# A change to a kernel

A Trainium2 kernel in Tile. Each change is traced through the code before it is run; then its result is given, and at the end why.

## The inputs

From the reference program:

~~~python
D_MODEL = 1024
BATCH = 1
SEQ = 1024
DEPTH = 1
GRID_W = 64
CTX_LEN = 256
N_HEADS = 8
QK_NOPE_DIM = 64
QK_ROPE_DIM = 32
V_HEAD_DIM = 64
QK_DIM = QK_NOPE_DIM + QK_ROPE_DIM
Q_LORA_RANK = 384
KV_LORA_RANK = 256
ROPE_BASE = 10000.0
Q_BLOCK = 128
LRU_WIDTH = 1280
LRU_BLOCKS = 10
LRU_BLOCK_W = LRU_WIDTH // LRU_BLOCKS
LRU_CONV_W = 4
LRU_C = 8.0
FFN_DIM = 2816
FFN_CONV_W = 3
EPS = 1e-6
OFF_KV = Q_LORA_RANK
OFF_KR = OFF_KV + KV_LORA_RANK
OFF_XB = OFF_KR + QK_ROPE_DIM
OFF_YB = OFF_XB + LRU_WIDTH
OFF_G = OFF_YB + LRU_WIDTH
IN_DIM = OFF_G + 2 * D_MODEL
kernel_name = "hybrid_mla_rglru_convffn_dit_block"
~~~

The reference program's inputs, by name, type and shape:

~~~text
x: float32 [1, 1024, 1024]
c: float32 [1, 1024]
ctx: float32 [1, 256, 1024]
c_ctx: float32 [1024]
w_mod: float32 [1, 1024, 6144]
b_mod: float32 [1, 6144]
norm1_g: float32 [1, 1024]
w_in: float32 [1, 1024, 5280]
b_gate: float32 [1, 2048]
q_norm_g: float32 [1, 384]
kv_norm_g: float32 [1, 256]
w_uq: float32 [1, 384, 768]
w_ukv: float32 [1, 256, 1024]
w_o_attn: float32 [1, 512, 1024]
lru_conv_w: float32 [1, 4, 1280]
lru_conv_b: float32 [1, 1280]
lru_w_a: float32 [1, 2, 10, 128, 128]
lru_b_a: float32 [1, 2, 1280]
lru_w_x: float32 [1, 2, 10, 128, 128]
lru_b_x: float32 [1, 2, 1280]
lru_lambda: float32 [1, 2, 1280]
w_o_lru: float32 [1, 1280, 1024]
w_out: float32 [1, 1024, 1024]
norm2_g: float32 [1, 1024]
w_up: float32 [1, 1024, 5632]
ffn_conv_w: float32 [1, 3, 2816]
ffn_conv_b: float32 [1, 2816]
w_down: float32 [1, 2816, 1024]
final_g: float32 [1024]
~~~

## The kernel

This version passes the check below. Parts that the changes do not touch are left out, as marked.

~~~python
from contextlib import ExitStack
from functools import partial
from itertools import islice
import numpy as np
import concourse.bass as bass
import concourse.tile as tile
from concourse import bass_isa, mybir
from concourse.masks import make_identity
F32 = mybir.dt.float32
F32R = mybir.dt.float32r
AF = mybir.ActivationFunctionType
OP = mybir.AluOpType
PSUM = bass.MemoryType.PSUM
RED = bass_isa.ReduceOp
P = 128
D = 1024
T = 1024
# ... lines 18 to 27 left out
NB = W // P
F = 2816
NF = F // P
# ... lines 31 to 34 left out
class Plan:
    def __init__(self):
        self.steps = {}
    def add(self, name, engine, cost, after, step=None):
        self.steps[name] = engine, cost, after, step
    def run(self):
        steps = self.steps
        users = {n: [] for n in steps}
        for n, (_, _, after, _) in steps.items():
            for m in after:
                users[m].append(n)
        left = {}
# ... lines 47 to 67 left out
        for step in order:
# ... lines 69 to 77 left out
_VOFF = {}
# ... lines 79 to 83 left out
class Block:
# ... lines 85 to 95 left out
    def fetch(self, src, n=D, pin=False):
        raw = self.wp.tile([P, D], F32, tag="wraw", bufs=3, name=self.name("wraw"))
        i = self.nc.sync.dma_start(raw[:, :n], src)
        if pin:
            self.tc.keep_in_program_order(i)
        return raw
# ... lines 102 to 117 left out
    def product(self, outs, wts, nk, before=lambda k: None):
# ... lines 119 to 125 left out
    def vec(self, key, j=0):
        o, _ = _VOFF[key]
        return self.vecs[:, o + j:o + j + 1]
    def run(self):
# ... lines 130 to 139 left out
        self.x2_d = [dt([P, D], f"x2d{n}") for n in range(T // P)]
# ... lines 141 to 144 left out
        with ExitStack() as ctx:
# ... lines 146 to 159 left out
            with pool("h", side="right") as hp:
                self.big = lambda n, dt=F32R: hp.tile([P, T], dt, tag="big", bufs=2 * NB, name=n)
# ... lines 162 to 190 left out
    def start(self):
# ... lines 192 to 200 left out
        with self.pool("st", side="right") as sp:
# ... lines 202 to 232 left out
            last = []
            counts = dict(w=0, k=0, x=0)
            for step in ORDER:
                what = step if step in "wk" else "x"
# ... lines 237 to 241 left out
                last = [name]
# ... lines 243 to 256 left out
            def square(g, h):
                pin(nc.scalar.activation(sq[g][h], x[g][:, 4 * h:4 * h + 4, :], AF.Square))
# ... lines 259 to 339 left out
    def rowscale(self, pool, xt, junk):
        nc = self.nc
        ss = pool.tile([P, 1], F32, tag="ss", bufs=4, name=self.name("ss"))
        nc.scalar.activation(junk, xt, AF.Square, accum_out=ss)
        sd = pool.tile([P, 1], F32, tag="sd", bufs=4, name=self.name("sd"))
        nc.scalar.activation(sd, ss, AF.Sqrt, bias=self.eps, scale=1.0 / D)
        r = pool.tile([P, 1], F32, tag="rs", bufs=4, name=self.name("rs"))
        nc.vector.reciprocal(r, sd)
        return r
# ... lines 349 to 367 left out
        nc.scalar.activation(hi, ps, AF.Copy, scale=g)
# ... lines 369 to 513 left out
    def lru(self):
# ... lines 515 to 540 left out
        with self.pool("lru") as sp, tc.manual_schedule(engines={mybir.EngineType.PE, mybir.EngineType.Activation,
# ... lines 542 to 555 left out
            def fetch():
                if todo:
                    m = todo.pop(0)
                    raws.append(self.fetch(a["wz"][m]) if m >= 0 else
                                self.fetch(a["wg"][-1 - m].rearrange("p a b -> p (a b)"), 4 * P))
# ... lines 561 to 571 left out
            def merge_gate(m):
                st = self.merge_gate(m, *ready.pop(0))
                prepare()
                nc.gpsimd.dma_start(self.gl_d[m], st)
            def conv(b, ps):
# ... lines 577 to 585 left out
                nc.scalar.activation(xh, xc, AF.Copy)
                return xc, xh, xl
            def gate(b, d, x, w, xh, xl):
                pg = pp.tile([P, 3 * 512], F32, tag="z", bufs=2, name=self.name("g"))
                outs = [(pg[:, c0:c0 + n], lambda k, p, c0=c0, n=n: (xh if p == 0 else xl)[:, c0:c0 + n]) for c0, n in SEGS]
                self.product(outs, lambda k, p: w[p][:, 2 * d + x, :], 1)
                t = T5(("ta", "tb")[x], "gate", bufs=2)
                nc.scalar.activation(t, pg[:, :A], AF.Sigmoid, bias=self.vec(("ba", "bx")[x], 2 * b + d))
                return t
            class Chain:
# ... lines 596 to 602 left out
                def less(c):
# ... lines 604 to 606 left out
                    nc.vector.scalar_tensor_tensor(s, s, 2.0, s, op0=OP.subtract, op1=OP.mult)
                def root(c):
                    nc.scalar.activation(c.s, c.s, AF.Sqrt, scale=-1.0)
                def scan(c):
                    av, u, s = c.r, c.u, c.s
                    nc.vector.tensor_tensor(u, u, s, op=OP.mult)
                    cs, ls = slice(T, A), slice(0, T)
# ... lines 614 to 621 left out
            def out(b, gy):
                so = sp.tile([P, 2, T], F32R, tag="lo", bufs=1, name=self.name("lruo"))
                self.split(gy, so[:, 0, :], so[:, 1, :])
                nc.gpsimd.dma_start(self.lru_d[b], so.bitcast(F32))
            def gate_weights(b):
                w = [sp.tile([P, 4, P], F32R, tag=t, bufs=1, name=self.name(t)) for t in ("ghi", "glo")]
                self.split(raws.pop(0)[:, :4 * P], *[t.rearrange("p a b -> p (a b)") for t in w])
                fetch()
                return w
            for _ in range(3):
                fetch()
            prepare()
            prepare()
            gy, chains = None, []
            for b in range(NB + 1):
# ... lines 637 to 641 left out
                for c in chains:
                    c.exp()
                for c in chains:
# ... lines 645 to 647 left out
                if not new:
                    merge_gate(next(rest))
                    for c in chains:
                        c.root()
                for c in chains[:1]:
                    c.scan()
                if new:
                    xc, xh, xl = conv(b, ps)
                    nc.vector.tensor_tensor(xl, xc, xh.bitcast(F32), op=OP.subtract)
                for c in chains[1:]:
# ... lines 658 to 665 left out
                for m in islice(rest, 1):
                    merge_gate(m)
                if chains:
                    gated(old, chains[0].s, chains[1].s)
                if not new:
                    out(b - 1, old)
                for _ in range(3):
# ... lines 673 to 678 left out
                if chains:
                    out(b - 1, old)
                chains = [Chain(b, d, t[2 * d], t[2 * d + 1]) for d in range(2)]
                for c in chains:
# ... lines 683 to 685 left out
            for _ in late:
                pass
    def attention(self):
# ... lines 689 to 695 left out
        halves = (slice(0, 512), slice(512, T))
# ... lines 697 to 699 left out
        class Unit:
            pass
        def keys(h):
            kt = sp.tile([QK + 1, 2, A], F32R, tag="k", bufs=2, name=f"k{h}")
            for c0, n in SEGS:
                cols = slice(c0, c0 + n)
# ... lines 706 to 708 left out
        def values(h):
            for b in range(NT // 2):
                vt = sp.tile([P, 2, P], F32R, tag="v", bufs=8, name=f"v{h}_{b}")
# ... lines 712 to 719 left out
        def unit(i):
# ... lines 721 to 723 left out
            r.own, r.oth = slice(64 * r.e, 64 * r.e + 64), slice(64 - 64 * r.e, 128 - 64 * r.e)
            r.cols = halves[r.c]
            r.k, r.v = kv[r.h]
            r.q = qs.pop(i)
# ... lines 728 to 731 left out
        def peak(r, x):
            ps = bank(f"x{r.i}_{x}")
# ... lines 734 to 748 left out
        def peak_row(r):
# ... lines 750 to 753 left out
            nc.scalar.activation(r.q[QK:, 0, :], ps[QK:QK + 1, :], AF.Copy)
        def score(r, b):
            s = r.s[b] = bank(f"s{r.i}_{b}")
# ... lines 757 to 760 left out
        def weight(r, b):
            r.p[b] = sp.tile([P, QC], F32, tag="p", bufs=4, name=f"p{r.i}_{b}")
            nc.scalar.activation(r.p[b], r.s.pop(b), AF.Exp, scale=SCALE)
            r.ph[b] = sp.tile([P, QC], F32R, tag="ph", bufs=4, name=f"ph{r.i}_{b}")
            nc.scalar.activation(r.ph[b], r.p[b], AF.Copy)
        def lower(r, b):
            r.pl[b] = sp.tile([P, QC], F32R, tag="pl", bufs=4, name=f"pl{r.i}_{b}")
            nc.vector.tensor_tensor(r.pl[b], r.p[b], r.ph[b].bitcast(F32), op=OP.subtract)
        def add(r, b):
            if b == 0:
                return
            if b == 1:
                r.acc = sp.tile([P, QC], F32, tag="acc", bufs=2, name=f"acc{r.i}")
            nc.gpsimd.tensor_tensor(r.acc, r.p[0] if b == 1 else r.acc, r.p[b], op=OP.add)
        def value(r, b):
            if b == 0:
                r.o = pp.tile([P, QC], F32, tag="o", bufs=1, name=f"o{r.i}")
            for n, pt in enumerate((r.ph, r.pl)):
                nc.tensor.matmul(r.o, r.v[b // 2][:, b % 2, :], pt.pop(b), start=(b == 0 and n == 0), stop=(b == NT - 1 and n == 1))
# ... lines 780 to 782 left out
        def total_row(r):
            nc.scalar.activation(r.acc[0:1], total(r, bank(f"sum{r.i}"))[0:1], AF.Copy)
# ... lines 785 to 787 left out
        def out_a(r):
# ... lines 789 to 791 left out
            nc.scalar.activation(r.ao, r.o[r.oth], AF.Copy)
        def out_b(r):
            nc.vector.tensor_tensor(r.ao, r.o[r.own], r.ao, op=OP.add)
        def invert(h, c0, c1):
            spread = lambda d: d[:, c0:c1].rearrange("o (p q) -> (o p) q", p=P)
            rs = sp.tile([P, T // P], F32, tag="rs", bufs=2, name=f"rs{h}_{c0}")[:, :(c1 - c0) // P]
            nc.sync.dma_start(rs, spread(self.sum_d[h]))
            late.append(lambda: nc.vector.reciprocal(rs, rs))
            def back():
# ... lines 801 to 803 left out
                rows = slice(VD * (h % 2), VD * (h % 2 + 1))
# ... lines 805 to 809 left out
        def between(j):
            x, n = ao[j], inv[j]
            for cols in halves:
                normal(j, slice(0, P), cols, nc.gpsimd)
                yield
            for cols in halves:
                nc.scalar.activation(n[:, cols].bitcast(F32R), x[:, cols], AF.Copy)
                yield
                nc.vector.tensor_tensor(x[:, cols].bitcast(F32R), x[:, cols], n[:, cols], op=OP.subtract)
                yield
            for p, t in enumerate((n, x)):
                nc.sync.dma_start(self.at_d[j][:, p, :], t)
            yield
        self.at = [None] * 4
        def outputs_load():
            for j in range(3):
                self.at[j] = [self.big(f"at{j}_{p}") for p in range(2)]
                for p in range(2):
                    nc.sync.dma_start(self.at[j][p].bitcast(F32), self.at_d[j][:, p])
            self.at[3] = [self.big(f"at3_{p}") for p in range(2)]
        def parts_of(rows, cols):
            x, (hi, lo) = ao[3][rows, cols], [t[rows, cols] for t in self.at[3]]
            nc.scalar.activation(hi, x, AF.Copy)
            nc.vector.tensor_tensor(lo, x, hi.bitcast(F32), op=OP.subtract)
# ... lines 834 to 853 left out
        def project_f(m, j):
            if m < KT:
                raws[m, j] = self.fetch(a["wol"][m][:, 5 * P * j:5 * P * (j + 1)], 5 * P)
        def project_w(m, j):
            parts[m, j] = self._load_w(None, 5 * P, raws.pop((m, j)))
            project_f(m + 1, j)
        def project(u):
# ... lines 861 to 866 left out
            k, (wp, rp) = q // 3, ((0, 0), (0, 1), (1, 0))[q % 3]
            nc.tensor.matmul(f, (hi, lo)[wp][:, k * P:(k + 1) * P], lt[5 * j + k][rp][:, g * 512:(g + 1) * 512],
# ... lines 869 to 871 left out
            if j == 1:
                cut = slice(g * 512, (g + 1) * 512)
                def evacuate():
                    if v == 2:
                        hold["gb"], hold["st"] = self.stage("gb"), self.stage("yb")
                        nc.sync.dma_start(hold["gb"], self.gl_d[KT + m])
                    gb, st = hold["gb"], hold["st"]
                    nc.scalar.activation(st[:, cut], f, AF.Copy)
# ... lines 880 to 885 left out
        clear, after = [], []
        def settle(l):
            while l:
                l.pop(0)()
        def recurrence(lo, hi):
            for n in range(lo, hi):
                for p in range(2):
                    t = self.lt[n][p] = self.big(f"l{n}_{p}")
                    tc.keep_in_program_order(nc.sync.dma_start(t.bitcast(F32), self.lru_d[n][:, p, :]))
        with tc.manual_schedule(engines={mybir.EngineType.PE, mybir.EngineType.Activation, mybir.EngineType.DVE,
                                         mybir.EngineType.Pool}):
            gate = *self.load_w(a["wz"][M_GL + 15]), self.stage("gst")
# ... lines 898 to 904 left out
            def gate_part(k):
                for j, (wp, rp) in enumerate(((0, 0), (0, 1), (1, 0))):
                    for g in range(2):
                        nc.tensor.matmul(gps[g], gate[wp][:, k * P:(k + 1) * P], self.hrhs(g)(k, rp),
# ... lines 909 to 926 left out
            for i in range(N):
# ... lines 928 to 940 left out
                for b in B5:
# ... lines 942 to 944 left out
                    if b == 0 and old is not None:
                        lower(old, NT - 1)
                    if b == 2 and old is not None:
# ... lines 948 to 950 left out
                    if b < 2 and old is not None:
# ... lines 952 to 954 left out
                    if b == 1 and old is not None:
                        out_a(old)
                    if new is not None:
                        for y in islice(pieces, PIECES[b] if b < len(PIECES) else 0):
# ... lines 959 to 966 left out
                    if b == 0 and old is not None:
                        add(old, NT - 1)
                    elif b > 0:
                        add(r, b - 1)
                    if b == 2 and old is not None:
                        total_row(old)
                    settle(after)
                    if b in (5, 8) and late:
                        late.pop(0)()
# ... lines 976 to 980 left out
                    if i == N - 1:
                        if b == 1:
                            for cols in halves:
                                normal(3, slice(0, VD), cols, nc.gpsimd)
                        if b == 2:
                            for m in range(EARLY):
                                woa[m] = self.fetch(a["woa"][m], 4 * P)
                        if b in (3, 4):
                            parts_of(slice(0, VD), halves[b - 3])
                        if b in (5, 6):
                            woa[b - 5] = self.both_parts(woa[b - 5], "wlo")
                        if b == 9:
                            normal(3, slice(VD, P), halves[0], nc.vector)
                            parts_of(slice(VD, P), halves[0])
# ... lines 995 to 1003 left out
            for k in range(3):
                raw = self.big(f"wo{k}", F32)
                nc.scalar.dma_start(raw, a["wout"][k])
                self.wo.append((raw, self.big(f"woh{k}"), self.big(f"wol{k}")))
            sums = self.fp.tile([P, 512], F32, tag="f", bufs=2, name="sums")
            early_psum()
            early(0, (0, 1))
            total(r, sums)
# ... lines 1012 to 1017 left out
            nc.vector.reciprocal(rec[r.own], sums[r.own])
# ... lines 1019 to 1024 left out
    def stage(self, n):
        return self.wp.tile([P, T], F32, tag="st", bufs=2, name=self.name(n))
    def merge_gate(self, m, hi, lo):
        st = self.stage("gst")
# ... lines 1029 to 1039 left out
    def late_mod(self, sp):
        nc, a, tc = self.nc, self.a, self.tc
        for v in range(4):
            acc = sp.tile([P, D], F32, tag="macc", bufs=2, name=f"macc{v}")
            for k in range(KT):
                w = sp.tile([P, D], F32, tag="mw", bufs=2, name=f"mw{v}_{k}")
# ... lines 1046 to 1051 left out
                yield
# ... lines 1053 to 1057 left out
    def merge(self, ctx):
        tc, nc, a = self.tc, self.nc, self.a
        self.g1r, self.g2r = (self.mp.tile([P, D], F32, name=f"g{v}r") for v in range(2))
# ... lines 1061 to 1066 left out
        with self.pool("mrg", side="right") as sp:
            ld = lambda n: sp.tile([P, D], F32, tag="ld", bufs=4, name=n)
            with tc.manual_schedule(engines=self.engines | {mybir.EngineType.SP}):
                raws = [self.fetch(a["woa"][m], 4 * P) for m in range(3, 6)]
                self.stage("place")
# ... lines 1072 to 1074 left out
                nc.gpsimd.dma_start(self.g1r, self.mod_d[0].to_broadcast([P, D]))
# ... lines 1076 to 1078 left out
    def merged(self, ctx, ld, raws):
# ... lines 1080 to 1082 left out
        def fetch():
            if todo:
                raws.append(self.fetch(*todo.pop(0)))
        def prepare(m):
            parts[m] = self.both_parts(raws.pop(0), "whi" if m in (3, 4, 7) else "wlo")
            fetch()
# ... lines 1089 to 1093 left out
        def gated(m, ps, meanwhile=lambda: None):
            ga, yb = loads[m]
            cuts = [slice(g * 512, (g + 1) * 512) for g in range(2)]
            for g, c in enumerate(cuts):
                nc.vector.tensor_tensor(ga[:, c], ga[:, c], ps[g], op=OP.mult)
            meanwhile()
            for g, c in enumerate(cuts):
# ... lines 1101 to 1108 left out
        def out_weights(k):
            if k < len(self.wo):
                raw, *w = self.wo[k]
            else:
                raw, w = raws.pop(0), (self.big(f"woh{k}"), self.big(f"wol{k}"))
            self.split(raw, *w)
            if k >= len(self.wo):
                fetch()
# ... lines 1117 to 1120 left out
        for m in range(KT):
            if m in self.ya:
                ps = self.ya[m]
            else:
                ps = [self.fp.tile([P, 512], F32, tag="f", bufs=2, name=f"ya{m}_{g}") if g and m % 2 == 1 else
                      self.app.tile([P, 512], F32, tag="s", bufs=5, name=f"ya{m}_{g}")
# ... lines 1127 to 1140 left out
    def mix(self, t, *cuts):
        if cuts[0][0] == 0:
            self.ms = [self.wp.tile([P, KT, P], F32R, tag=("whi", "wlo")[p], bufs=self.spare, name=f"ms{p}_{t}") for p in range(2)]
        g, t4 = t // 4, t % 4
        for k0, k1 in cuts:
            self.split(self.mg[g][:, k0:k1, t4 * P:(t4 + 1) * P], *[m[:, k0:k1, :] for m in self.ms])
        return self.ms
    def projected(self, ld):
# ... lines 1149 to 1155 left out
        def turned(g, xs):
            hf = self.hf[g] = self.half(f"hf{g}")
            for k in range(KT):
                ps = self.fp.tile([P, 512], F32, tag="f", bufs=2, name=f"tq{g}_{k}")
# ... lines 1160 to 1162 left out
                if g == 0:
                    hi, lo = (b[:, k, :] for b in self.b0)
                    nc.vector.tensor_copy(hi, hf[:, k, :])
                    nc.vector.tensor_tensor(lo, hf[:, k, :], hi.bitcast(F32), op=OP.subtract)
                yield
        xs, scaled, due, last = [[], []], [lambda: None], [], T // P - 1
        xt = {}
        self.setup_up()
        def load(t):
            if t <= last:
                xt[t] = ld(f"xt{t}") if t > 3 else self.big(f"xt{t}", F32)
                nc.sync.dma_start(xt[t], a["x"][t * P:(t + 1) * P, :])
        def projected(t, ps):
            scaled.pop(0)()
            tmp = self.stage("gy")
            nc.vector.tensor_tensor(tmp, ps, self.g1r, op=OP.mult)
            nc.vector.tensor_tensor(xt[t], xt[t], tmp, op=OP.add)
            nc.gpsimd.dma_start(self.x2_d[t], xt[t])
            if t == 0:
                tc.keep_in_program_order(nc.gpsimd.dma_start(self.g2r, self.mod_d[3].to_broadcast([P, D])))
            if t == last:
                for f in (0, 1):
                    self.operand(f, 2)
            r = self.rowscale(self.wp, xt[t], self.stage("junk"))
            soon = t % 4 == 3
            if soon:
                xn = self.wp.tile([P, D], F32, tag="wraw", bufs=3, name=f"xn{t}") if t < last else self.big(f"xn{t}", F32)
            xs[t // 4].append(xn if soon else xt[t])
            scaled.append(partial(nc.vector.tensor_scalar, xs[t // 4][-1], xt[t], r, None, op0=OP.mult))
            if soon:
                scaled.pop()()
                scaled.append(lambda: None)
        load(0)
        load(1)
        for t in range(T // P):
            ms = self.ms
            load(t + 2)
            if t == last - 2:
# ... lines 1201 to 1206 stand in the diff
                turns = turned(0, xs[0])
            def before(k):
                if k >= (5 if t == 4 else 0):
                    next(turns, None)
                if k == 5 and due:
                    due.pop()()
# ... lines 1213 to 1220 stand in the diff
                due.pop()()
        self.ps_ctx.close()
        self.upp = self.ps_ctx.enter_context(self.pool("up_ps", space=PSUM))
        for f in (0, 1):
            self.times(f, 1)
        p1 = self.stage("p1")
# ... lines 1227 to 1238 stand in the diff
            next(turns)
            h0, h1 = self.hf
            if k < 4:
                nc.vector.tensor_tensor(h0[:, k, :], h1[:, k, :], h0[:, k, :], op=OP.subtract)
            else:
                nc.vector.tensor_tensor(h1[:, k - 4, :], h1[:, k, :], h1[:, k - 4, :], op=OP.subtract)
            if 0 < k < 5:
                self.right_parts(5, k - 1)
            self.times(k // 4, 2, (k % 4,))
            if k > 5:
                self.operand(k - 6, 5)
# ... lines 1250 to 1263 stand in the diff
        raw = (self.rg if i in (5, 4) else self.ra)[f]
        return raw[:, 512:] if i in (2, 3, 4) else raw[:, :512]
    def wsum(self, f, i, by=None):
        by = self.nc.vector if by is None else by
        a, g, s3 = self.ra[f], self.rg[f], self.s3[f]
        a11, a12, a21, a22 = a[:, :512], a[:, 512:], g[:, :512], g[:, 512:]
        out, x, y, op = {7: (s3, a11, a21, OP.subtract), 5: (a21, a21, a22, OP.add),
                         6: (a11, a21, a11, OP.subtract), 3: (a12, a12, a11, OP.subtract)}[i]
        by.tensor_tensor(out, x, y, op=op)
    def high(self, f, i):
        tag = ("whi", "wlo")[f] if f < 2 else {1: "whi", 4: "whi", 6: "wlo", 3: "wlo"}.get(i, "op")
        if tag == "op":
            t = self.ups.tile([P, D], F32R, tag="op", bufs=3, name=f"op{f}_{i}")
        else:
            t = self.wp.tile([P, D], F32R, tag=tag, bufs=self.spare, name=f"op{f}_{i}")
        self.op[f, i] = t[:, :512], t[:, 512:]
        self.nc.scalar.activation(t[:, :512], self.left(f, i), AF.Copy)
    def low(self, f, i):
        hi, lo = self.op[f, i]
        self.nc.vector.tensor_tensor(lo, self.left(f, i), hi.bitcast(F32), op=OP.subtract)
# ... lines 1284 to 1286 left out
    def right(self, i, k, p):
# ... lines 1288 to 1290 left out
    def right_parts(self, i, k):
        h0, h1 = self.hf
        if k % 2 == 0:
            self.bt[i, k // 2] = [self.big(f"b{i}_{k}_{p}") for p in range(2)]
        src = {5: h0, 6: h0, 7: h1}[i][:, k, :] if i > 4 else {4: h0, 3: h1}[i][:, 4 + k, :]
        self.split(src, *[self.right(i, k, p) for p in range(2)])
    def bank(self, f, i):
        n = f, {1: 0, 2: 0, 4: 0, 6: 1, 7: 1, 5: 2, 3: 2}[i]
        if n not in self.banks:
            self.banks[n] = self.upp.tile([P, 512], F32, tag="u", bufs=6, name=f"u{n[0]}_{n[1]}")
        return self.banks[n]
    def times(self, f, i, ks=range(4)):
        ps, w = self.bank(f, i), self.op[f, i]
        first, final = i in (1, 6, 5, 4), i in (2, 7, 3, 4)
        for k in ks:
            for j, (wp, rp) in enumerate(((0, 0), (0, 1), (1, 0))):
                self.nc.tensor.matmul(ps, w[wp][:, k * P:(k + 1) * P], self.right(i, k, rp), start=(first and k == 0 and j == 0),
                                      stop=(final and k == 3 and j == 2), skip_group_check=True)
    def c_first(self, f):
        self.nc.scalar.activation(self.p1[f], self.bank(f, 1), AF.Copy)
    def c_11(self, f):
        self.nc.scalar.activation(self.c[f][:, :512], self.bank(f, 1), AF.Copy)
# ... lines 1313 to 1318 left out
    def c_22(self, f):
        self.c_sum(self.pg[f][:, 512:], self.p1[f], self.bank(f, 5))
    def c_21(self, f):
        self.c_sum(self.pg[f][:, :512], self.p1[f], self.bank(f, 4))
# ... lines 1323 to 1325 left out
    def e_center(self, f):
        self.ta = self.stage("ta")
# ... lines 1328 to 1330 left out
        stt(ta[:, 1:], c[:, :T - 1], self.vec("fw", 3 * f), ta[:, 1:], op0=OP.mult, op1=OP.add)
        stt(ta[:, :T - 1], c[:, 1:], self.vec("fw", 3 * f + 2), ta[:, :T - 1], op0=OP.mult, op1=OP.add)
    def e_silu(self, f):
        self.nc.scalar.activation(self.ta, self.ta, AF.Silu)
# ... lines 1335 to 1354 stand in the diff
            self.nc.sync.dma_start(self.wd[e], self.a["wdn"][2 * k + e])
# ... lines 1356 to 1380 stand in the diff
                self.c[f] = cp.tile([P, T], F32, tag="c", bufs=2, name=f"c{f}")
                self.pg[f] = (cp if f % 4 < 2 else self.ups).tile([P, T], F32, tag="pg", bufs=2, name=f"pg{f}")
            def fetch_up(f):
                if f < NF:
                    self.ra[f] = self.fetch(a["wup"][f])
            def fetch_gate(f):
                if f < NF:
                    self.rg[f] = self.stage("graw2") if f == 2 else self.ups.tile([P, D], F32, tag="graw", bufs=1, name=f"graw{f}")
                    nc.sync.dma_start(self.rg[f], a["wup"][NF + f])
                    self.s3[f] = self.g1r[:, f % 2 * 512:f % 2 * 512 + 512]
            def right(i):
                for k in range(4):
                    self.right_parts(i, k)
            def first_sum(f):
# ... lines 1395 to 1407 stand in the diff
            both(self.times, 5)
            both(self.operand, 6)
            right(6)
            both(self.times, 6)
            both(self.operand, 7)
            for k in range(4):
                if k > 1:
                    self.c_u2(k - 2)
                self.right_parts(7, k)
            both(self.times, 7)
# ... lines 1418 to 1427 stand in the diff
            self.f_ctx.close()
            self.ups = ups_ctx.enter_context(self.pool("up"))
            fetch_up(3)
            high(2, 1)
# ... lines 1432 to 1435 left out
            wsum(2, 7)
            wsum(2, 5)
            wsum(2, 6)
# ... lines 1439 to 1441 left out
            high(2, 5)
            high(2, 2)
            self.e_sides(0)
            self.e_silu(0)
# ... lines 1446 to 1452 stand in the diff
            low(2, 4)
            for f in range(2, NF):
                n = f + 1
# ... lines 1456 to 1463 stand in the diff
                wsum(f, 3)
                high(f, 3)
                self.c_12(f - 1)
                self.e_center(f - 1)
# ... lines 1468 to 1478 left out
                    high(n, 1)
                if f > 2:
                    self.c_u2(f)
                if new:
# ... lines 1483 to 1509 stand in the diff
                if new:
                    low(n, 2)
                    high(n, 7)
# ... lines 1513 to 1518 stand in the diff
                low(n, 7)
                low(n, 4)
            down = Down(self)
            for n in range(3):
                down.fetch(n)
# ... lines 1524 to 1527 left out
            down.prepare(1)
            self.e_center(f)
            down.prepare(2)
            self.e_sides(f)
# ... lines 1532 to 1539 stand in the diff
            with self.pool("x2") as xp, self.pool("dn_ps", space=PSUM) as pp:
                down.run(xp, pp)
class Down:
    ORDER = 1, 6, 2, 5, 7, 3, 4
    AHEAD, REST, PAIRS = 3, 5, NF // 2
    def __init__(self, b):
        self.b, self.nc = b, b.nc
        self.steps = [(i, k) for i in self.ORDER for k in range(self.PAIRS)]
        self.raws, self.parts, self.xp = {}, {}, None
    def fetch(self, n):
        if n < len(self.steps):
# ... lines 1551 to 1564 stand in the diff
        first, final = i in (1, 6, 5, 7), i in (2, 3, 4, 6)
# ... lines 1566 to 1622 stand in the diff
        for n in range(last):
            i, k = self.steps[n]
            if n:
                self.prepare(n + self.AHEAD)
            if k == 0 and n:
# ... lines 1628 to 1637 stand in the diff
            step()
        for n in range(last + self.AHEAD, len(self.steps)):
            self.prepare(n)
# ... lines 1641 to 1656 stand in the diff
        k, m = w.shape
        return f(w.reshape(k // P, P, m // P, P).transpose(2, 1, 0, 3))
    def col(v):
# ... lines 1660 to 1665 left out
    a["wz"] = tiles(np.concatenate([w_in[:, o_kv:o_kr], w_in[:, :o_kv], w_in[:, o_xb:]], axis=1)).reshape(-1, P, D)
# ... lines 1667 to 1680 left out
    a["woa"] = tiles(i["w_o_attn"][0]).reshape(KT, P, 4 * P)
    a["wol"] = tiles(i["w_o_lru"][0]).reshape(KT, P, W)
    a["wout"] = f(i["w_out"][0].reshape(KT, P, D))
    a["wup"] = tiles(i["w_up"][0]).reshape(2 * NF, P, D)
    a["wdn"] = f(i["w_down"][0].reshape(NF, P, D))
# ... lines 1686 to 1691 left out
    parts = {
# ... lines 1693 to 1697 left out
        "fw": i["ffn_conv_w"][0].reshape(3, NF, P).transpose(2, 1, 0).reshape(P, 3 * NF),
        "fb": col(i["ffn_conv_b"][0]), "c": c2,
    }
    a["vecs"] = f(np.concatenate([parts[k] for k, _ in _VECS], axis=1))
# ... lines 1702 to 1720 left out
~~~

## The check

Each version is built for the chip and then run in the instruction-level simulator with its race detector on. The run must end, and the outputs must be finite and agree with the reference within bounds. A version can fail by a data race, a semaphore race, a deadlock, NaN or inf, wrong values, a read of memory that it has not written, or a refusal by the build. The simulator fills memory that was never written with NaN and refuses most reads of bytes that still belong to an earlier tile. Tile gives a tile its slot at its first write; tiles of one tag take their slots in the order in which the code first writes them, while other ready work may be reordered; a deadlock over slots is found when the kernel is built. The race detector takes semaphore waits and drains, with what follows from them, as order. Queue order serves between TensorE's matmuls and transposes, except in the row-tile case below; on another engine it does not order a compute instruction's write after an earlier compute instruction's read, whatever the distance. It also counts as data races, when nothing orders them, two engines on one PSUM bank and 32-partition quadrant, reads included; two matmuls from different row tiles of one tiling mode into one bank and quadrant; and two Pool instructions in which different Q7 cores both read or both write the same 16 partitions, the cores being counted from each operand's start partition. A wait on an engine's compute instruction covers its earlier compute instructions. Most reads of SBUF or PSUM bytes last written under another tensor's name are refused, padding included.

## Change 1, to the kernel above

~~~diff
--- before.py
+++ after.py
@@ -1201,6 +1201,8 @@
                 self.ra[0], self.ra[1] = self.fetch(a["wup"][0]), self.fetch(a["wup"][1])
             if t == last - 1:
                 self.rg[0] = self.fetch(a["wup"][NF])
+                self.rg[1] = self.big("g1raw", F32)
+                nc.sync.dma_start(self.rg[1], a["wup"][NF + 1])
             ps = pp.tile([P, D], F32, tag="z", bufs=3, name=f"yo{t}")
             outs = [(ps[:, c0:c0 + n], lambda k, p, c0=c0, n=n: wt[k][p][:, c0:c0 + n]) for c0, n in SEGS[:2]]
             if t == 4:
@@ -1213,8 +1215,13 @@
                 if k == 3 and t < last:
                     self.mix(t + 1, (0, 8))
                 elif k == 3:
+                    s3 = self.big("s3", F32)
                     for f in (0, 1):
                         self.operand(f, 1)
+                        self.s3[f] = s3[:, f * 512:(f + 1) * 512]
+                elif k in (4, 6) and t == last:
+                    for i in (7, 5, 6):
+                        self.wsum(k // 2 - 2, i)
             self.product(outs, lambda k, p: ms[p][:, k, :], KT, before)
             due.append(partial(projected, t, ps))
             if t != 4:
@@ -1227,12 +1234,6 @@
         for f in (0, 1):
             self.p1[f] = p1[:, f * 512:(f + 1) * 512]
             self.c_first(f)
-        self.rg[1] = self.stage("g1raw")
-        nc.sync.dma_start(self.rg[1], a["wup"][NF + 1])
-        for f in (0, 1):
-            self.s3[f] = self.g1r[:, f * 512:(f + 1) * 512]
-            for i in (7, 5, 6, 3):
-                self.wsum(f, i, nc.gpsimd)
         nc.scalar.activation(self.wp.tile([P, 1], F32, tag="ss", bufs=4, name="warm"), self.eps, AF.Silu)
         turns = turned(1, xs[1])
         for k in range(KT):
@@ -1250,14 +1251,16 @@
     def setup_up(self):
         self.ra, self.rg, self.s3, self.op, self.banks, self.p1, self.c, self.pg, self.bt = ({} for _ in range(9))
         self.ups = None
-        quarters = lambda n: [self.tc.dram_tile([P, 512], F32, name=f"{n}{k}") for k in range(NF // 2)]
         tiles = lambda n: [self.tc.dram_tile([P, T], F32, name=f"{n}{k}") for k in range(NF // 2)]
         first, second = (lambda l: [t[:, :512] for t in l]), (lambda l: [t[:, 512:] for t in l])
-        self.a65, self.a34, self.b57, self.b43 = (tiles(n) for n in ("da65", "da34", "db57", "db43"))
-        self.left_d = {1: quarters("da1"), 2: quarters("da2"), 7: quarters("da7"), 6: first(self.a65), 5: second(self.a65),
-                       3: first(self.a34), 4: second(self.a34)}
-        self.right_d = {1: quarters("db1"), 2: quarters("db2"), 6: quarters("db6"), 5: first(self.b57), 7: second(self.b57),
-                        4: first(self.b43), 3: second(self.b43)}
+        self.a11 = [self.tc.dram_tile([P, 512], F32, name=f"da1_{k}") for k in range(NF // 2)]
+        self.a24, self.a67, self.a35, self.b57, self.b46 = (tiles(n) for n in ("da24", "da67", "da35", "db57", "db46"))
+        self.left_d = {1: self.a11, 2: first(self.a24), 4: second(self.a24), 6: first(self.a67), 7: second(self.a67),
+                       3: first(self.a35), 5: second(self.a35)}
+        wd = self.a["wdn"]
+        even, odd = [wd[f] for f in range(0, NF, 2)], [wd[f] for f in range(1, NF, 2)]
+        self.right_d = {1: first(even), 2: first(odd), 3: second(odd), 5: first(self.b57), 7: second(self.b57),
+                        4: first(self.b46), 6: second(self.b46)}
     def left(self, f, i):
         if i == 7:
             return self.s3[f]
@@ -1335,20 +1338,22 @@
     def e_gated(self, f):
         g = self.pg[f]
         self.nc.vector.tensor_tensor(g, g, self.ta, op=OP.mult)
-    def e_quarter(self, f):
-        self.nc.sync.dma_start(self.left_d[1 + f % 2][f // 2], self.pg[f][:, :512])
+    def e_store(self, f):
+        if f % 2 == 0:
+            self.nc.gpsimd.dma_start(self.a11[f // 2], self.pg[f][:, :512])
+        else:
+            self.nc.gpsimd.dma_start(self.a24[f // 2], self.pg[f])
     def e_sums(self, k):
-        nc, (x, y) = self.nc, (self.pg.pop(f) for f in (2 * k, 2 * k + 1))
-        s3 = self.stage("s3")[:, :512]
+        nc, (x, y) = self.nc, (self.pg[f] for f in (2 * k, 2 * k + 1))
         a11, a21, a12, a22 = x[:, :512], x[:, 512:], y[:, :512], y[:, 512:]
-        tt, sub = nc.gpsimd.tensor_tensor, OP.subtract
-        tt(s3, a11, a21, op=sub)
-        nc.gpsimd.dma_start(self.left_d[7][k], s3)
-        tt(a21, a21, a22, op=OP.add)
-        tt(a11, a21, a11, op=sub)
-        nc.gpsimd.dma_start(self.a65[k], x)
-        tt(a12, a12, a11, op=sub)
-        nc.gpsimd.dma_start(self.a34[k], y)
+        tt, sub = nc.vector.tensor_tensor, OP.subtract
+        yield tt(a22, a21, a22, op=OP.add)
+        yield tt(a21, a11, a21, op=sub)
+        yield tt(a11, a22, a11, op=sub)
+        nc.gpsimd.dma_start(self.a67[k], x)
+        yield tt(a12, a12, a11, op=sub)
+        nc.gpsimd.dma_start(self.a35[k], y)
+        yield
     def w_fetch(self, k):
         self.wd = [self.ups.tile([P, D], F32, tag="wdr", bufs=2, name=f"wdr{2 * k + e}") for e in range(2)]
         for e in range(2):
@@ -1356,25 +1361,19 @@
     def w_sums(self, k):
         nc, (x, y) = self.nc, self.wd
         b11, b12, b21, b22 = x[:, :512], x[:, 512:], y[:, :512], y[:, 512:]
-        tt, sub = nc.gpsimd.tensor_tensor, OP.subtract
-        tt(x, x, self.g2r, op=OP.mult)
-        nc.gpsimd.dma_start(self.right_d[1][k], b11)
-        tt(y, y, self.g2r, op=OP.mult)
-        nc.gpsimd.dma_start(self.right_d[2][k], b21)
-        tt(b11, b12, b11, op=sub)
-        tt(b12, b22, b12, op=sub)
+        tt, sub = nc.vector.tensor_tensor, OP.subtract
+        yield tt(b11, b12, b11, op=sub)
+        yield tt(b12, b22, b12, op=sub)
         nc.gpsimd.dma_start(self.b57[k], x)
-        tt(b21, b21, b22, op=sub)
-        tt(b21, b21, b11, op=OP.add)
-        nc.gpsimd.dma_start(self.b43[k], y)
-        tt(b11, b22, b11, op=sub)
-        nc.gpsimd.dma_start(self.right_d[6][k], b11)
+        yield tt(b22, b22, b11, op=sub)
+        yield tt(b21, b21, b22, op=sub)
+        nc.gpsimd.dma_start(self.b46[k], y)
+        yield
     def channel_mixer(self):
         tc, nc, a = self.tc, self.nc, self.a
         right_ctx, ups_ctx = ExitStack(), ExitStack()
         with tc.manual_schedule(engines=self.engines | {mybir.EngineType.SP, mybir.EngineType.Pool}):
             cp = right_ctx.enter_context(self.pool("cpg", side="right"))
-            chains = {3: 0, 5: 1, 7: 2, 9: 3, 11: 4, 12: 5, 13: 6, 15: 7, 17: 8, 19: 9, 21: 10}
             h0, h1 = self.hf
             high, low, wsum = self.high, self.low, self.wsum
             def new_cpg(f):
@@ -1395,13 +1394,18 @@
                 new_cpg(f)
                 self.p1[f] = self.pg[f][:, :512]
                 self.c_first(f)
+            sums = {}
+            def two(what, k):
+                if (what, k) not in sums:
+                    sums[what, k] = (self.e_sums if what == "a" else self.w_sums)(k)
+                for _ in islice(sums[what, k], 2):
+                    pass
             def both(step, *args):
                 for f in (0, 1):
                     step(f, *args)
+            tt = nc.vector.tensor_tensor
             for k in range(4):
-                nc.gpsimd.tensor_tensor(h0[:, k, :], h1[:, 4 + k, :], h0[:, k, :], op=OP.subtract)
-            for k in range(4):
-                nc.gpsimd.tensor_tensor(h0[:, 4 + k, :], h0[:, 4 + k, :], h0[:, k, :], op=OP.subtract)
+                tt(h0[:, k, :], h1[:, 4 + k, :], h0[:, k, :], op=OP.subtract)
             for f in (0, 1):
                 new_cpg(f)
                 self.c_11(f)
@@ -1418,10 +1422,13 @@
             both(self.operand, 4)
             fetch_up(2)
             fetch_gate(2)
+            for k in range(4):
+                tt(h0[:, 4 + k, :], h0[:, 4 + k, :], h0[:, k, :], op=OP.subtract)
             right(4)
             both(self.c_u3)
             both(self.c_22)
             both(self.times, 4)
+            both(wsum, 3)
             both(self.operand, 3)
             right(3)
             both(self.times, 3)
@@ -1446,7 +1453,7 @@
             low(2, 5)
             high(2, 7)
             self.e_gated(0)
-            self.e_quarter(0)
+            self.e_store(0)
             low(2, 2)
             low(2, 7)
             high(2, 4)
@@ -1456,8 +1463,8 @@
                 new = n < NF
                 fetch_gate(n)
                 fetch_up(n + 1)
-                if f in chains:
-                    self.w_fetch(chains[f])
+                if f % 2 == 0:
+                    self.w_fetch(f // 2 - 1)
                 self.times(f, 1)
                 if f == 2:
                     first_sum(f)
@@ -1483,27 +1490,25 @@
                     wsum(n, 7)
                 if f > 2:
                     self.e_gated(f - 1)
-                    self.e_quarter(f - 1)
+                    self.e_store(f - 1)
                 self.times(f, 2)
                 if new:
                     wsum(n, 5)
                     high(n, 5)
                     low(n, 1)
+                two(*(("w", "a")[f % 2], f // 2 - 1))
                 self.times(f, 7)
                 self.c_11(f)
                 if f == 2:
                     self.e_silu(1)
                     self.e_gated(1)
-                    self.e_quarter(1)
-                if f % 2 == 0:
-                    self.e_sums(f // 2 - 1)
-                if f in chains:
-                    self.w_sums(chains[f])
+                    self.e_store(1)
                 if new:
                     wsum(n, 6)
                     high(n, 2)
                     high(n, 6)
                     low(n, 5)
+                two(*(("a", "w")[f % 2], f // 2 - 1))
                 self.times(f, 4)
                 self.c_u3(f)
                 self.c_22(f)
@@ -1513,6 +1518,7 @@
                     low(n, 6)
                 self.times(f, 3)
                 if not new:
+                    self.w_fetch(NF // 2 - 1)
                     break
                 self.c_21(f)
                 high(n, 4)
@@ -1532,8 +1538,9 @@
             down.prepare(3)
             self.e_silu(f)
             self.e_gated(f)
-            self.e_quarter(f)
-            self.e_sums(NF // 2 - 1)
+            self.e_store(f)
+            for what in "waaw":
+                two(what, NF // 2 - 1)
             ups_ctx.close()
             self.b_ctx.close()
             right_ctx.close()
@@ -1551,14 +1558,14 @@
             i, k = self.steps[n]
             b = self.b
             raw = self.raws[n] = (b.wp.tile([P, D], F32, tag="wraw", bufs=3, name=f"dr{n}") if self.xp is None else
-                                  self.xp.tile([P, D], F32, tag="dr", bufs=5, name=f"dr{n}"))
+                                  self.xp.tile([P, D], F32, tag="dr", bufs=4, name=f"dr{n}"))
             self.nc.sync.dma_start(raw[:, :512], b.left_d[i][k])
             self.nc.sync.dma_start(raw[:, 512:], b.right_d[i][k])
     def prepare(self, n):
         if n < len(self.steps):
             self.parts[n] = [self.b.big(f"dp{n}_{p}") for p in range(2)]
             self.b.split(self.raws.pop(n), *self.parts[n])
-            self.fetch(n + (3 if self.xp is None else 5))
+            self.fetch(n + (3 if self.xp is None else 4))
     def times(self, n, t):
         i, k = self.steps[n]
         parts, ps = self.parts[n], self.bank[i][t]
@@ -1566,57 +1573,55 @@
         for j, (lp, rp) in enumerate(((0, 0), (0, 1), (1, 0))):
             self.nc.tensor.matmul(ps, parts[lp][:, t * P:(t + 1) * P], parts[rp][:, 512:], start=(first and k == 0 and j == 0),
                                   stop=(final and k == self.PAIRS - 1 and j == 2), skip_group_check=True)
-    def out(self, t):
-        b, nc, x = self.b, self.nc, self.x2[t]
-        o = self.xp.tile([P, D], F32, tag="o", bufs=2, name=f"o{t}")
-        r = b.rowscale(b.wp, x, b.stage("junk"))
-        nc.vector.scalar_tensor_tensor(o, x, r, b.g1r, op0=OP.mult, op1=OP.mult)
-        nc.sync.dma_start(b.out[t * P:(t + 1) * P, :], o)
-    def half_square(self, t, c):
-        b = self.b
-        s = self.xp.tile([P, 1], F32, name=f"ss{t}_{c}")
-        junk = b.stage("junk")[:, :512]
-        self.nc.scalar.activation(junk, self.x2[t][:, c * 512:(c + 1) * 512], AF.Square, accum_out=s)
-        return s
     def run(self, xp, pp):
         b, nc = self.b, self.nc
         self.xp = xp
-        for n in range(7, 9):
+        for n in range(7, 8):
             self.fetch(n)
         tile = lambda n: pp.tile([P, 512], F32, name=n)
         one = [tile(f"da{t}") for t in range(4)]
         two = [tile(f"db{t}") if t < 2 else b.fp.tile([P, 512], F32, tag="f", bufs=2, name=f"db{t}") for t in range(4)]
         self.bank = {1: one, 2: one, 7: one, 4: one, 6: two, 5: two, 3: two}
-        x2 = self.x2 = [xp.tile([P, D], F32, name=f"x2_{t}") for t in range(T // P)]
+        y = [xp.tile([P, D], F32, name=f"y{t}") for t in range(T // P)]
         u = xp.tile([P, 4, 512], F32, name="u")
+        x2 = {}
         tt = nc.vector.tensor_tensor
         left, right = slice(0, 512), slice(512, D)
-        def add(t, c, y):
-            x = x2[t][:, c]
-            tt(x, x, y, op=OP.add)
+        def fetch_x(t):
+            x2[t] = xp.tile([P, D], F32, tag="x2", bufs=3, name=f"x2_{t}")
+            nc.sync.dma_start(x2[t], b.x2_d[t])
+        def residual(t, c, x):
+            tt(x, x, b.g2r[:, c], op=OP.mult)
+            tt(x, x, x2[t][:, c], op=OP.add)
+        def square(t, c):
+            s = xp.tile([P, 1], F32, name=f"ss{t}_{c.start}")
+            junk = b.stage("junk")
+            nc.scalar.activation(junk[:, c], y[t][:, c], AF.Square, accum_out=s)
+            return s
+        def scaled(t, r, cuts):
+            o = xp.tile([P, D], F32, tag="o", bufs=2, name=f"o{t}")
+            for c in cuts:
+                nc.vector.scalar_tensor_tensor(o[:, c], y[t][:, c], r, b.g1r[:, c], op0=OP.mult, op1=OP.mult)
+                nc.sync.dma_start(b.out[t * P:(t + 1) * P, c], o[:, c])
         def after(i):
             for t in range(4):
-                if i == 1:
-                    yield lambda: nc.scalar.activation(u[:, t, :], one[t], AF.Copy)
-                if i == 6:
-                    yield lambda: tt(u[:, t, :], u[:, t, :], two[t], op=OP.add)
-                if i == 2:
-                    yield lambda: add(t, left, one[t])
-                if i == 5:
-                    yield lambda: add(4 + t, right, two[t])
-                if i == 7:
-                    yield lambda: add(4 + t, right, one[t])
-                if i == 3:
-                    yield lambda: add(t, right, two[t])
+                yield {1: lambda: nc.scalar.activation(u[:, t, :], one[t], AF.Copy),
+                       6: lambda: tt(u[:, t, :], u[:, t, :], two[t], op=OP.add),
+                       2: lambda: nc.scalar.activation(y[t][:, left], one[t], AF.Copy),
+                       5: lambda: tt(y[4 + t][:, right], u[:, t, :], two[t], op=OP.add),
+                       7: lambda: tt(y[4 + t][:, right], y[4 + t][:, right], one[t], op=OP.add),
+                       3: lambda: tt(y[t][:, right], u[:, t, :], two[t], op=OP.add)}[i]
+            if i != 3:
+                return
+            whole = slice(0, D)
             for t in range(4):
-                if i == 2:
-                    yield lambda: (add(t, right, u[:, t, :]), add(4 + t, left, u[:, t, :]))
-                if i == 5:
-                    yield lambda: add(4 + t, right, u[:, t, :])
-                if i == 7:
-                    yield lambda: self.ss.update({t: self.half_square(4 + t, 1)})
-                if i == 3:
-                    yield lambda: self.out(t)
+                yield lambda: fetch_x(t)
+                yield lambda: residual(t, whole, y[t])
+                yield lambda: scaled(t, b.rowscale(b.wp, y[t], b.stage("junk")), (whole,))
+            for t in range(4):
+                yield lambda: fetch_x(4 + t)
+                yield lambda: residual(4 + t, right, y[4 + t][:, right])
+                yield lambda: (residual(4 + t, left, u[:, t, :]), self.ss.update({t: square(4 + t, right)}))
         self.ss = {}
         pending = iter(())
         last = len(self.steps) - self.REST
@@ -1628,10 +1633,8 @@
                 pending = after(self.ORDER[self.ORDER.index(i) - 1])
             for t in range(4):
                 self.times(n, t)
-            for step in islice(pending, 2):
+            for step in islice(pending, 4):
                 step()
-            if n < 8:
-                nc.sync.dma_start(x2[n], b.x2_d[n])
             if n == 8:
                 nc.sync.dma_start(b.g1r, b.a["rows"][4:5].to_broadcast([P, D]))
         for step in pending:
@@ -1641,16 +1644,14 @@
         for t in range(4):
             for n in range(last, len(self.steps)):
                 self.times(n, t)
-            add(4 + t, left, one[t])
-            x = x2[4 + t]
-            s = self.half_square(4 + t, 0)
+            x = y[4 + t][:, left]
+            tt(x, one[t], b.g2r[:, left], op=OP.mult)
+            tt(x, x, u[:, t, :], op=OP.add)
+            s = square(4 + t, left)
             nc.vector.tensor_scalar(self.ss[t], self.ss[t], 1.0 / D, EPS, op0=OP.mult, op1=OP.add)
             nc.scalar.activation(s, s, AF.Sqrt, bias=self.ss[t], scale=1.0 / D)
             nc.vector.reciprocal(s, s)
-            o = xp.tile([P, D], F32, tag="o", bufs=2, name=f"o{4 + t}")
-            for c in (left, right):
-                nc.vector.scalar_tensor_tensor(o[:, c], x[:, c], s, b.g1r[:, c], op0=OP.mult, op1=OP.mult)
-                nc.sync.dma_start(b.out[(4 + t) * P:(5 + t) * P, c], o[:, c])
+            scaled(4 + t, s, (left, right))
 def layout(i):
     f = np.ascontiguousarray
     def tiles(w):
~~~

### Trace

1. The hunks in order.
- Projection loop: `rg[1]` becomes `big("g1raw")`, loaded on sync at t = last-1. `s3` is one `big` tile. `wsum` 7, 5, 6 run on DVE at k = 4 and 6 of t = last.
- After the loop: the old stage `g1raw`, the `g1r`-backed `s3` and the Pool sums go.
- `setup_up`: new DRAM tiles `a11`, `a24`, `a67`, `a35`, `b57`, `b46`. `right_d[1]`, `[2]`, `[3]` point into input `wdn`.
- `e_quarter` becomes `e_store`, on the gpsimd queue. `e_sums` and `w_sums` become generators on DVE, and the `g2r` product is dropped.
- `channel_mixer`: `chains` goes. `sums` and `two` arrive, `h0` updates move to DVE with the second set later, and `both(wsum, 3)` moves.
- The f loop: `w_fetch` on even f and two `two` calls per f. `w_fetch(10)` comes at the break, then `for what in "waaw"`.
- `Down`: `dr` bufs 5 to 4, new `y` tiles, `x2` bufs 3, `g2r` applied at the end, four pending steps per n.

2. Do the four block sums still form a valid seven-product scheme? In `e_sums`, a22 becomes A21+A22 (S1), a21 becomes A11-A21 (S3), a11 becomes S1-A11 (S2) and a12 becomes A12-S2 (S4). So `a67` = (S2, S3) and `a35` = (S4, S1), matching `left_d` 6, 7, 3, 5. In `w_sums`, b11 = B12-B11 (T1), b12 = B22-B12 (T3), b22 = B22-T1 (T2) and b21 = B21-T2 (-T4). `b57` = (T1, T3) and `b46` = (-T4, T2) match `right_d` 5, 7, 4, 6. The algebra closes.

3. Do the bank accumulations match? u = P1, then + P6. Bank one holds P1+P2 after i = 2, which is the top-left block. y[4+t] right = u + P5, then + P7. Bank two then holds P5+P3, and y[t] right = u + P5 + P3. The last bank one is P7-P4, and adding u gives the bottom-left block. `first` = (1, 6, 5, 7) starts the right groups. `g2r` multiplies each result once, and u is multiplied and joined with x2 only after the four i = 3 reads of it. This closes.

4. Late binding of `t` in the lambdas of `after`: each lambda is called while the generator stands at its yield, both under `islice(pending, 4)` and in `for step in pending`. `t` is therefore current. For i = 3 there are 4 + 12 + 12 = 28 items. Steps n = 66..71 take 24 and the drain takes 4. This closes.

5. The raw ring in `Down`: `down.fetch` 0..2, then `prepare(0..3)` fetches 3..6 in `wraw`. `run` fetches 7, `prepare(4)` fetches 8, and `prepare(7)` fetches 11 after splitting 7. The live `dr` tiles are 7, 8, 9, 10, exactly 4 slots, and the split of 7 precedes the write of 11. No step is skipped or fetched twice.

6. Are the generators advanced far enough? `two` does `for _ in islice(sums[what, k], 2): pass`. `islice` with a stop of 2 calls `next` exactly twice and returns without a third.
- k = 0: at f = 2 the calls are `two("w", 0)` and then `two("a", 0)`. At f = 3, f // 2 - 1 is again 0, and the calls are `two("a", 0)` and `two("w", 0)`. Each generator gets 2 + 2 = 4 `next` calls.
- k = 4: f = 10 and f = 11 give the same 4.
- k = 9: f = 20 and f = 21, where both calls stand before the break. Again 4.
- k = 10: `"waaw"` has two w and two a, so 4 each.

7. The generators are counted against those 4 calls. `w_sums`: next 1 emits T1, next 2 emits T3, next 3 emits `dma_start(self.b57[k], x)` and T2, and next 4 emits -T4 and stops at `yield tt(b21, b21, b22, op=sub)`. The line `nc.gpsimd.dma_start(self.b46[k], y)` stands after that yield and before the bare `yield`, so it needs a fifth `next`. `e_sums`: next 1 emits S1, next 2 emits S3, next 3 emits S2, and next 4 emits `dma_start(self.a67[k], x)` and S4. `nc.gpsimd.dma_start(self.a35[k], y)` likewise needs a fifth.

8. Could another line supply the fifth `next`? `sums` is a new local of `channel_mixer` and its only user is `two`. The lines left out are unchanged from a version that had neither `sums` nor `two`, so they cannot advance these generators. The key (what, k) changes at the next even f and is never revisited. When a suspended generator is dropped, its body does not continue. The DMAs into `b46` and `a35` are therefore emitted for no k from 0 to 10.

9. Who reads these tiles? `Down.fetch(n)` issues `dma_start(raw[:, :512], b.left_d[i][k])` and `dma_start(raw[:, 512:], b.right_d[i][k])`. Steps 0..10 (i = 1) use `a11` and `wdn`, both written. Step 11 has i = 6, k = 0: its left is `a67[0]`, written, and its right is the second half of `b46[0]`. `b46[0]` has no writer anywhere, since `setup_up` only allocates it. i = 5 reads `a35`, i = 3 reads `a35`, and i = 4 reads `b46`, with the same result. The read does not depend on schedule.

10. Remaining places, briefly. `w_fetch(10)` rebinds `self.wd` only after the k = 9 generator has captured its tiles, and the reused `wdr` slots are ordered behind their readers. `e_store(1)` is traced at f = 2 before `two("a", 0)`, so `a24[0]` gets the unsummed values. `e_store(21)` precedes `"waaw"`. The `h0[4+k]` update moves past the products 5, 6 and 7, whose `right_parts` use h0[:4] and h1, and before `right(4)`. The moved `wsum(f, 3)` comes after the last use of A12 and before its operand. All DVE and ScalarE operands added are SBUF, or PSUM with one PSUM input. The `xp` pool grows by 8 KiB: the y tiles take the old x2 space, `x2` adds 12 and `dr` gives back 4. The full total and the `big` occupancy rest on lines left out.

11. Forecast: the certain fault is the missing fifth `next`, which leaves `b46` and `a35` unwritten. The first to meet it is the fetch of step 11, reading `b46[0]`. This is a read of never-written DRAM. NaN in the products would only follow from it, so the read itself is ranked first.

Verdict before the run: it reads memory that it has not written, or goes out of bounds (chance of passing: 4 in 100).

### Result

The version produced NaN or inf.

~~~text
NonfiniteError: db460_9218 has 65536 nan elements, 100%
~~~

## Trying a fix

Steps 7 to 9 found this. `db460_9218` is `b46[0]`. Its 65536 NaN elements, 100%, are 128 x 512, the half read as `right_d[6][0]`. The repair emits each closing store within four `next` calls, for `a35` as well; moving the last stop behind the store leaves every call count alone.

~~~diff
--- before.py
+++ after.py
@@ -1352,5 +1352,5 @@
         yield tt(a11, a22, a11, op=sub)
         nc.gpsimd.dma_start(self.a67[k], x)
-        yield tt(a12, a12, a11, op=sub)
+        tt(a12, a12, a11, op=sub)
         nc.gpsimd.dma_start(self.a35[k], y)
         yield
@@ -1367,5 +1367,5 @@
         nc.gpsimd.dma_start(self.b57[k], x)
         yield tt(b22, b22, b11, op=sub)
-        yield tt(b21, b21, b22, op=sub)
+        tt(b21, b21, b22, op=sub)
         nc.gpsimd.dma_start(self.b46[k], y)
         yield
~~~

The fourth `next` now emits the last sum and its store, then stops at the bare `yield`, so `b46` and `a35` are written for k = 0 to 10. The stores of pair k come before `w_fetch(k + 1)` and before `ups_ctx.close()`, so the new reads of the ring slots should be ordered. The risk left is a fault that the NaN hid in the later `Down` steps, in the order of the slots or the error bound; the algebra closes. Chance of passing: 84 in 100.

The patched version passed the check.

The run confirms that the two moved stops cure the fault: the fourth `next` now emits both closing stores, for `b46` and `a35`, and nothing NaN remains behind them. The patched version was not run on a chip. The patch adds no order beyond that of the stores and gives up no part of the change. The two edits were tested only together.

## Why change 1 failed

The rule comes from the code: a generator body runs only as far as its `next` calls take it, and a line behind the last yield reached is never emitted. Each call of `two` makes two `next` calls, and each generator gets two such calls, so four in all. Before the change `e_sums` and `w_sums` were plain functions, so one call emitted every store.

A chip would be harmed: the stores are absent from the program, so the products would use whatever DRAM held.

The trace in hindsight. Steps 7 to 9 decided it, and they hold. The trace expected the unwritten read to be met ahead of NaN in the products; the check reported that read as NaN in the source tile, so the verdict had the fault right and its label different.

Step 1 lists `b57` among the new DRAM tiles, but the old `setup_up` already had it.

The patched version's pass settles the doubt on the `xp` pool and `big` occupancy in step 10, which rested on left-out lines.

To carry over. When straight-line code is turned into a generator advanced a fixed number of times, count the `next` calls against the yields and check that every line that must be emitted, the last store included, stands at or before the last yield reached.
